# A change to a kernel

A Trainium2 kernel in Tile. Each change is traced through the code before it is run; then its result is given, and at the end why.

## The inputs

From the reference program:

~~~python
D_MODEL = 1024
BATCH = 1
SEQ = 512
DEPTH = 1
HEAD_DIM = 64
SB_HEADS = 8
SW_HEADS = 8
SW_KV_HEADS = 2
SW_GROUP = SW_HEADS // SW_KV_HEADS
WINDOW = 128
BLOCK = 128
D_FF = 4 * D_MODEL
PLE_DIM = 256
N_BUCKETS = 32
MAX_DISTANCE = 128
EPS = 1e-6
SB_W = SB_HEADS * HEAD_DIM
SW_QW = SW_HEADS * HEAD_DIM
SW_KVW = SW_KV_HEADS * HEAD_DIM
IN_COLS = 3 * SB_W + SW_QW + 2 * SW_KVW + 2 * D_MODEL
kernel_name = "stick_breaking_swa_sink_hybrid_block"
_first_inputs = setup_inputs
_narrow_inputs = setup_inputs
_drawn_inputs = setup_inputs
def setup_inputs(seed: int = 0) -> dict:
    key = jax.random.key(seed)
    ks = jax.random.split(key, 20)
    f32 = jnp.float32
    def nrm(k, shape, fan_in):
        return jax.random.normal(k, shape, f32) * (fan_in ** -0.5)
    return {
        "x": jax.random.normal(ks[0], (BATCH, SEQ, D_MODEL), f32),
        "p": jax.random.normal(ks[1], (DEPTH, BATCH, SEQ, PLE_DIM), f32),
        "w_in": nrm(ks[2], (DEPTH, D_MODEL, IN_COLS), D_MODEL),
        "w_up_a": nrm(ks[3], (DEPTH, SB_W, D_MODEL), SB_W),
        "w_up_b": nrm(ks[4], (DEPTH, SW_QW, D_MODEL), SW_QW),
        "w_o": nrm(ks[5], (DEPTH, D_MODEL, D_MODEL), D_MODEL),
        "w_ff1": nrm(ks[6], (DEPTH, D_MODEL, D_FF), D_MODEL),
        "w_ff2": nrm(ks[7], (DEPTH, D_FF, D_MODEL), D_FF),
        "w_pe": nrm(ks[8], (DEPTH, PLE_DIM, D_MODEL), PLE_DIM),
        "w_pg": nrm(ks[9], (DEPTH, D_MODEL, D_MODEL), D_MODEL),
        "g_mix": 1.0 + 0.01 * jax.random.normal(ks[10], (DEPTH, D_MODEL), f32),
        "g_mlp": 1.0 + 0.01 * jax.random.normal(ks[11], (DEPTH, D_MODEL), f32),
        "g_pe": 1.0 + 0.01 * jax.random.normal(ks[12], (DEPTH, D_MODEL), f32),
        "g_final": 1.0 + 0.01 * jax.random.normal(ks[13], (D_MODEL,), f32),
        "sinks": 0.5 * jax.random.normal(ks[14], (DEPTH, SW_HEADS), f32),
        "rel_bias": 0.5 * jax.random.normal(ks[15], (N_BUCKETS, SW_HEADS), f32),
    }
def setup_inputs(seed=0):
    import zlib
    import numpy as np
    out = dict(_first_inputs(seed))
    spreads = {}
    factors = {}
    for name, (base, spread) in spreads.items():
        noise = np.random.default_rng([zlib.crc32(name.encode()), seed]).standard_normal(out[name].shape)
        drawn = base * np.exp(spread * noise) if base else spread * noise
        out[name] = __import__('jax').numpy.asarray(drawn.astype(out[name].dtype))
    for name, factor in factors.items():
        out[name] = (out[name] * factor).astype(out[name].dtype)
    return out
def setup_inputs(seed=0):
    out = dict(_narrow_inputs(seed))
    wider = {'g_mix': 12.0, 'g_mlp': 7.61, 'g_pe': 12.0, 'g_final': 6.2, 'sinks': 12.0}
    for name, times in wider.items():
        mean = out[name].mean()
        out[name] = (mean + times * (out[name] - mean)).astype(out[name].dtype)
    return out
def setup_inputs(seed=0):
    import zlib
    import numpy as np
    out = dict(_drawn_inputs(seed))
    spreads = {}
    factors = {'g_pe': 3.916}
    for name, (base, spread) in spreads.items():
        noise = np.random.default_rng([zlib.crc32(name.encode()), seed]).standard_normal(out[name].shape)
        drawn = base * np.exp(spread * noise) if base else spread * noise
        out[name] = __import__('jax').numpy.asarray(drawn.astype(out[name].dtype))
    for name, factor in factors.items():
        out[name] = (out[name] * factor).astype(out[name].dtype)
    return out
~~~

## The kernel

This version passes the check below.

~~~python
import math
from contextlib import ExitStack
import numpy as np
import concourse.bass as bass
import concourse.tile as tile
from concourse import mybir
from concourse.masks import make_identity
from concourse._compat import with_exitstack
F32 = mybir.dt.float32
F32R = mybir.dt.float32r
I32 = mybir.dt.int32
AF = mybir.ActivationFunctionType
ALU = mybir.AluOpType
P = 128
S = 512
D = 1024
HD = 64
DFF = 4096
PLE = 256
NT = S // P
KD = D // P
U = 1024
EPS = 1e-6
NEG = -1.0e30
QS = HD ** -0.5
N_BUCKETS = 32
MAX_DISTANCE = 128
WARM = 12
FIRST = 3
FOUR = ("p", "p", "z", "z")
QA, KA, VA, QB, KB, VB, GA, GB = 0, 512, 1024, 1536, 2048, 2176, 2304, 3328
SB_OFF = {3: 0, 2: 512, 0: 896, 1: 1024}
SB_W = 1280
@with_exitstack
def trunk(ctx, tc, xT_in, pT_in, w_in, w_up_a, w_up_b, w_o, w_ff1, w_ff2, w_pe, w_pg, g_final, pack, scratch, out):
    nc = tc.nc
    cpool = ctx.enter_context(tc.tile_pool(name="cpool", bufs=1))
    wpool = ctx.enter_context(tc.tile_pool(name="wpool", bufs=1))
    spool = ctx.enter_context(tc.tile_pool(name="spool", bufs=1))
    bpool = ctx.enter_context(tc.tile_pool(name="bpool", bufs=2))
    apool = ctx.enter_context(tc.tile_pool(name="apool", bufs=4))
    tpool = ctx.enter_context(tc.tile_pool(name="tpool", bufs=4))
    pspool = ctx.enter_context(tc.tile_pool(name="pspool", bufs=1, space=bass.MemoryType.PSUM))
    slots = {"h": 16, "x": 8, "a": 8, "qk": 12, "w": 12, "t": 4}
    banks = {"p": 3, "z": 2, "at": 2, "o": 1}
    every = ["p", "p", "p", "z", "z", "at", "at", "o"]
    def f32(ap):
        return ap.bitcast(F32)
    def slot(name, tag, dt=F32):
        return spool.tile([P, S], dt, tag=tag, name=name, bufs=slots[tag])
    def pair(name, tag):
        return slot(name + "h", tag, F32R), slot(name + "l", tag, F32R)
    def big(name, i):
        return bpool.tile([P, 2048], F32R, tag=f"big{i}", name=name, bufs=2)
    def small(name, n):
        return tpool.tile([P, n], F32, tag=f"t{n}", name=name)
    def bank(name, tag="p"):
        return pspool.tile([P, S], F32, tag=tag, name=name, bufs=banks[tag])
    def split(hi, lo, src, g=None):
        if g is None:
            nc.scalar.copy(hi, src)
            nc.vector.tensor_tensor(lo, src, f32(hi), op=ALU.subtract)
        else:
            nc.scalar.activation(hi, src, AF.Copy, scale=g)
            nc.vector.scalar_tensor_tensor(lo, src, g, f32(hi), op0=ALU.mult, op1=ALU.subtract)
    count = [0]
    def unit(src, n, dest=None):
        count[0] += 1
        i = count[0]
        raw = wpool.tile([P, U], F32, tag="raw", name=f"wr{i}", bufs=4)
        nc.sync.dma_start(raw, src)
        hi, lo = dest or [wpool.tile([P, U], F32R, tag=f"w{e}", name=f"w{e}{i}", bufs=3) for e in ("hi", "lo")]
        split(hi, lo, raw)
        return [b.rearrange("p (k c) -> p k c", c=n) for b in (hi, lo)]
    def mm3(ps, ahi, alo, bhi, blo, start, stop):
        nc.tensor.matmul(ps, ahi, bhi, start=start, stop=False)
        nc.tensor.matmul(ps, ahi, blo, start=False, stop=False)
        nc.tensor.matmul(ps, alo, bhi, start=False, stop=stop)
    def columns(ps, w, acts, c=0, start=True, stop=True):
        whi, wlo = w
        n = len(acts)
        for k, (hi, lo) in enumerate(acts):
            mm3(ps, whi[:, k, c:c + P], wlo[:, k, c:c + P], hi, lo, start and k == 0, stop and k == n - 1)
    def rsqrt(name, v, n):
        y = small(name + "y", n)
        t = small(name + "t", n)
        w = small(name + "w", n)
        ts, tt = nc.vector.tensor_scalar, nc.vector.tensor_tensor
        def residue():
            if n == 1:
                nc.vector.scalar_tensor_tensor(w, y, v, y, op0=ALU.mult, op1=ALU.mult)
            else:
                tt(w, y, y, op=ALU.mult)
                tt(w, w, v, op=ALU.mult)
        ts(y.bitcast(I32), v.bitcast(I32), -0.5, 0x5F1FFFF9, op0=ALU.mult, op1=ALU.add)
        residue()
        ts(t, w, -0.703952253, 0.703952253 * 2.38924456, op0=ALU.mult, op1=ALU.add)
        tt(y, y, t, op=ALU.mult)
        residue()
        ts(t, w, 0.375, -1.25, op0=ALU.mult, op1=ALU.add)
        if n == 1:
            ts(t, t, w, 1.875, op0=ALU.mult, op1=ALU.add)
        else:
            tt(t, t, w, op=ALU.mult)
            ts(t, t, 1.875, None, op0=ALU.add)
        tt(y, y, t, op=ALU.mult)
        return y
    def rsqrt_mean(name, ss, n):
        v = small(name + "v", n)
        nc.vector.tensor_scalar(v, ss, 1.0 / D, EPS, op0=ALU.mult, op1=ALU.add)
        return rsqrt(name, v, n)
    ident = cpool.tile([P, P], F32, name="ident")
    ones = cpool.tile([P, P], F32, name="ones")
    nc.vector.memset(ones, 1.0)
    warm = small("warm", 1)
    nc.scalar.activation(warm, ones[:, 0:1], AF.Exp)
    wps = bank("warm", "o")
    for i in range(WARM):
        nc.tensor.matmul(wps[:, :P], ones, ones, start=True, stop=True)
    pk = cpool.tile([P, 168], F32, name="pk")
    nc.scalar.dma_start(pk, pack)
    sink = pk[:, 24:32]
    def gcol(i, k):
        return pk[:, 8 * i + k:8 * i + k + 1]
    make_identity(nc, ident)
    def row_bcast(name, r):
        d = slot(name + "d", "t")
        for t in range(NT):
            nc.vector.tensor_scalar(d[:, t * P:(t + 1) * P], ident, r[:, t:t + 1], None, op0=ALU.mult)
        ps = bank(name + "ps", "o")
        nc.tensor.matmul(ps, ones, d, start=True, stop=True)
        rb = cpool.tile([P, S], F32, tag="rb", name=name)
        nc.vector.tensor_copy(rb, ps)
        return rb
    def mean_rsqrt(name, accs):
        ps = bank(name + "ss", "o")
        for t in range(NT):
            for i, acc in enumerate(accs):
                nc.tensor.matmul(ps[:, 2 * t:2 * t + 1], acc[:, t * P:(t + 1) * P], ones[:, 0:1],
                                 start=(i == 0), stop=(i == len(accs) - 1))
        return rsqrt_mean(name, ps.rearrange("p (a b) -> p a b", b=2)[:, 0:4, 0], 4)
    xk = [slot(f"xk{k}", "x") for k in range(KD)]
    h1 = [pair(f"h1_{k}", "h") for k in range(KD)]
    with tc.manual_schedule(engines={mybir.EngineType.Activation, mybir.EngineType.DVE}):
        wk = unit(w_in[0], P)
        for k in range(KD):
            if k == FIRST:
                wv = unit(w_in[1], P)
            nc.sync.dma_start(xk[k], xT_in[k * P:(k + 1) * P, :])
            split(*h1[k], xk[k], gcol(0, k))
        wq0 = unit(w_in[2], P)
        sq = []
        for k in range(KD):
            sq.append(slot(f"s1sq{k}", "w"))
            nc.scalar.activation(sq[k], xk[k], AF.Square)
            if k % 4:
                e = nc.gpsimd if k < 4 else nc.vector
                e.tensor_tensor(sq[k // 4 * 4], sq[k // 4 * 4], sq[k], op=ALU.add)
        wq1 = unit(w_in[3], P)
        r1 = cpool.tile([P, 4], F32, name="r1")
        nc.vector.tensor_copy(r1, mean_rsqrt("r1", [sq[0], sq[4]]))
        rb = row_bcast("rb1", r1)
    kps = bank("kb")
    columns(kps, wk, h1)
    vps = bank("vb")
    columns(vps, wv, h1)
    qps = []
    for i in range(4):
        qps.append(bank(f"qb{i}", ("p", "z", "z", "at")[i]))
        columns(qps[i], (wq0, wq1)[i] if i < 2 else unit(w_in[2 + i], P), h1)
    bps = bank("bps", "o")
    nc.tensor.matmul(bps[:8, :P], pk[:N_BUCKETS, 160:168], pk[:N_BUCKETS, 32:160], start=True, stop=True)
    cvec = slot("cvec", "w")[:8]
    nc.gpsimd.memset(cvec, NEG)
    nc.vector.tensor_copy(cvec[:, P - 1:2 * P - 1], bps[:8, :P])
    nc.gpsimd.dma_start(scratch, cvec)
    hank = []
    for i in range(4):
        h = slot(f"hank{i}", "a").rearrange("p (a b) -> p a b", a=2)
        nc.gpsimd.dma_start(h, bass.AP(scratch.tensor, scratch.offset + 2 * i * S, [[1, P], [S, 2], [1, 256]]))
        hank.append(h)
    def scaled(t, ps, row):
        nc.vector.tensor_tensor(t, ps, row, op=ALU.mult)
        return t
    def q_stack(name, ps, tag):
        t = scaled(slot(name + "t", "t"), ps, rb)
        e = slot(name + "e", tag, F32R)
        o = slot(name + "o", tag, F32R)
        nc.scalar.mul(e[0:64], t[0:64], QS)
        nc.scalar.mul(o[64:128], t[64:128], QS)
        nc.vector.scalar_tensor_tensor(e[64:128], t[0:64], QS, f32(e[0:64]), op0=ALU.mult, op1=ALU.subtract)
        nc.vector.scalar_tensor_tensor(o[0:64], t[64:128], QS, f32(o[64:128]), op0=ALU.mult, op1=ALU.subtract)
        return e, o
    def k_dup(name, ps, tag):
        t = scaled(slot(name + "t", "t"), ps, rb)
        e = slot(name + "e", tag, F32R)
        o = slot(name + "o", tag, F32R)
        nc.scalar.copy(e[0:64], t[0:64])
        nc.scalar.copy(o[64:128], t[64:128])
        nc.scalar.copy(e[64:128], t[0:64])
        nc.scalar.copy(o[0:64], t[64:128])
        return t, e, o
    t, kbe, kbo = k_dup("kb", kps, "a")
    kle = slot("kble", "a", F32R)
    klo = slot("kblo", "a", F32R)
    for a, b in ((0, 64), (64, 128)):
        nc.vector.tensor_tensor(kle[a:b], t[0:64], f32(kbe[0:64]), op=ALU.subtract)
        nc.vector.tensor_tensor(klo[a:b], t[64:128], f32(kbo[64:128]), op=ALU.subtract)
    kb_hi, kb_lo = (kbe, kbo), (kle, klo)
    t = scaled(slot("vbt", "t"), vps, rb)
    ps = bank("vbT", "o")
    for i in range(NT):
        nc.tensor.transpose(ps[:, i * P:(i + 1) * P], t[:, i * P:(i + 1) * P], ident)
    ps = ps.rearrange("p (s c) -> p s c", s=NT)
    vb = cpool.tile([P, NT, 2, 2, HD], F32R, tag="vb", name="vb")
    for kv in range(2):
        src = ps[:, :, kv * HD:(kv + 1) * HD]
        split(vb[:, :, kv, kv, :], vb[:, :, kv, 1 - kv, :], src)
    qb = []
    for i in range(4):
        qb += q_stack(f"qb{i}", qps[i], "x")
    va2 = [big(f"va{i}", 0).rearrange("p (s a b c d) -> p s a b c d", s=2, a=4, b=2, c=2) for i in range(2)]
    va = [va2[t // 2][:, t % 2] for t in range(NT)]
    ob_hi = big("ob_hi", 1)
    ob_lo = big("ob_lo", 1)
    def sliding(n):
        nk = 256 if n else 128
        per = S // nk
        k0 = (n - 1) * P if n else 0
        m = small(f"m{n}", 8)
        acc = small(f"acc{n}", 8)
        e_of = {}
        for kv in range(2):
            s = apool.tile([P, SB_W], F32, tag="sb", name=f"s{n}_{kv}")
            for h0 in range(4 * kv, 4 * kv + 4, per):
                ps = bank(f"z{n}_{h0}", "z")
                for h in range(h0, h0 + per):
                    c = (h - h0) * nk
                    lhs = qb[h][:, n * P:(n + 1) * P]
                    nc.tensor.matmul(ps[:, c:c + nk], lhs, kb_hi[kv][:, k0:k0 + nk], start=True, stop=False)
                    nc.tensor.matmul(ps[:, c:c + nk], lhs, kb_lo[kv][:, k0:k0 + nk], start=False, stop=True)
                for h in range(h0, h0 + per):
                    c = (h - h0) * nk
                    e_of[h] = s[:, (h % 4) * nk:(h % 4 + 1) * nk]
                    nc.vector.tensor_tensor_reduce(
                        e_of[h], ps[:, c:c + nk], hank[h // 2][:, h % 2, nk - 1::-1], 1.0, sink[:, h:h + 1],
                        ALU.add, ALU.max, accum_out=m[:, h:h + 1])
        neg = small(f"neg{n}", 8)
        nc.vector.tensor_scalar(neg, m, -1.0, None, op0=ALU.mult)
        es = small(f"es{n}", 8)
        nc.vector.tensor_tensor(es, sink, neg, op=ALU.add)
        nc.scalar.activation(es, es, AF.Exp)
        for h in range(8):
            nc.scalar.activation(e_of[h], e_of[h], AF.Exp, bias=neg[:, h:h + 1], accum_out=acc[:, h:h + 1])
        nc.vector.tensor_tensor(acc, acc, es, op=ALU.add)
        rd = small(f"rd{n}", 8)
        nc.vector.reciprocal(rd, acc)
        for h in range(8):
            nc.scalar.mul(e_of[h], e_of[h], rd[:, h:h + 1])
        ob32 = slot(f"ob32_{n}", "w")
        for kv in range(2):
            po = bank(f"o{n}_{kv}", "o")
            nb = nk // P
            for b in range(nb):
                pt = bank(f"pt{n}_{kv}_{b}", "at")
                for g in range(4):
                    nc.tensor.transpose(pt[:, g * P:(g + 1) * P], e_of[kv * 4 + g][:, b * P:(b + 1) * P], ident)
                hi, lo = pair(f"pT{n}_{kv}_{b}", "w")
                split(hi, lo, pt)
                lhs = vb[:, n - nb + 1 + b, kv, :, :]
                nc.tensor.matmul(po, lhs, hi, start=(b == 0), stop=False)
                nc.tensor.matmul(po, lhs, lo, start=False, stop=(b == nb - 1))
            a, o = kv * HD, (1 - kv) * HD
            tmp = slot(f"otmp{n}_{kv}", "w")
            nc.scalar.copy(tmp[a:a + HD], po[o:o + HD])
            nc.vector.tensor_tensor(ob32[a:a + HD], po[a:a + HD], tmp[a:a + HD], op=ALU.add)
        v = ob32.rearrange("p (g t) -> p g t", g=4)
        dst = [b.rearrange("p (g t) -> p g t", g=4)[:, :, n * P:(n + 1) * P] for b in (ob_hi, ob_lo)]
        split(*dst, v)
    ob = [(ob_hi[:, g * S:(g + 1) * S], ob_lo[:, g * S:(g + 1) * S]) for g in range(4)]
    def values():
        for c in range(2):
            w = [unit(w_in[6 + 2 * c + i], 256) for i in range(2)]
            ps = [bank(f"va{c}{i}") for i in range(2)]
            for t in range(NT):
                cols = slice(t * P, (t + 1) * P)
                dst = ps[t // 2][:, t % 2 * 256:(t % 2 + 1) * 256]
                for k in range(KD):
                    whi, wlo = [b[:, k % 4, :] for b in w[k // 4]]
                    hi, lo = h1[k]
                    mm3(dst, hi[:, cols], lo[:, cols], whi, wlo, k == 0, k == KD - 1)
            for t in range(NT):
                src = ps[t // 2][:, t % 2 * 256:(t % 2 + 1) * 256].rearrange("p (a b d) -> p a b d", a=2, b=2)
                dst = va[t][:, 2 * c:2 * c + 2]
                for par in range(2):
                    split(dst[:, :, par, par, :], dst[:, :, par, 1 - par, :], src[:, :, par, :], r1[:, t:t + 1])
    qk = {}
    def project(pr):
        ps = bank(f"qa{pr}")
        columns(ps, unit(w_in[10 + 2 * pr], P), h1)
        q2 = q_stack(f"qa{pr}", ps, "qk")
        ps = bank(f"ka{pr}")
        columns(ps, unit(w_in[11 + 2 * pr], P), h1)
        t, *k2 = k_dup(f"ka{pr}", ps, "qk")
        kl = [slot(f"ka{pr}l{par}", "qk", F32R) for par in range(2)]
        for par in range(2):
            a = par * HD
            for b in (0, HD):
                nc.vector.tensor_tensor(kl[par][b:b + HD], t[a:a + HD], f32(k2[par][a:a + HD]), op=ALU.subtract)
        qk[pr] = (q2, k2, kl)
    oa = []
    def breaking(pr):
        q2, k2, kl = qk[pr]
        o32 = slot(f"oa32_{pr}", "w")
        for par in range(2):
            h = 2 * pr + par
            a, o = par * HD, (1 - par) * HD
            q, k, kb = q2[par], k2[par], kl[par]
            beta = apool.tile([P, SB_W], F32, tag="sb", name=f"beta{h}")
            keep = apool.tile([P, SB_W], F32, tag="sb", name=f"keep{h}")
            for tiles in ((3,), (2, 0), (1,)):
                ps = bank(f"sz{h}_{tiles[0]}", "z")
                c = 0
                for i in tiles:
                    w = P * (i + 1)
                    cols = slice(i * P, (i + 1) * P)
                    nc.tensor.matmul(ps[:, c:c + w], q[:, cols], k[:, :w], start=True, stop=False)
                    nc.tensor.matmul(ps[:, c:c + w], q[:, cols], kb[:, :w], start=False, stop=True)
                    c += w
                c0 = SB_OFF[tiles[0]]
                nc.scalar.activation(keep[:, c0:c0 + c], ps[:, :c], AF.Sigmoid, scale=-1.0)
                nc.scalar.activation(beta[:, c0:c0 + c], ps[:, :c], AF.Sigmoid)
            for tl, fill in ((keep, 1.0), (beta, 0.0)):
                three = bass.AP(tl.tensor, tl[:, 384:512].offset, [list(tl.ap[0]), [384, 3], [1, P]])
                nc.gpsimd.affine_select(out=three, in_=three, pattern=[[0, 3], [-1, P]], compare_op=ALU.is_gt,
                                        fill=fill, base=0, channel_multiplier=1)
                one = tl[:, 896:1024]
                nc.gpsimd.affine_select(out=one, in_=one, pattern=[[-1, P]], compare_op=ALU.is_gt,
                                        fill=fill, base=0, channel_multiplier=1)
            for i in range(NT):
                c0, w = SB_OFF[i], P * (i + 1)
                rev = keep[:, c0:c0 + w][:, ::-1]
                nc.vector.tensor_tensor_scan(rev, rev, rev, 1.0, op0=ALU.mult, op1=ALU.min)
            nc.vector.tensor_tensor(beta[:, :SB_W - 1], beta[:, :SB_W - 1], keep[:, 1:], op=ALU.mult)
            po = bank(f"so{h}", "o")
            at = {}
            for group in ((0,), (1, 3), (2,)):
                pt = bank(f"at{h}_{group[0]}", "at")
                hi, lo = pair(f"aT{h}_{group[0]}", "w")
                c = 0
                for j in group:
                    at[j] = (hi, lo, c)
                    for i in range(j, NT):
                        c0 = SB_OFF[i] + j * P
                        nc.tensor.transpose(pt[:, c:c + P], beta[:, c0:c0 + P], ident)
                        c += P
                split(hi[:, :c], lo[:, :c], pt[:, :c])
            for j in range(NT):
                hi, lo, c = at[j]
                w = S - j * P
                lhs = va[j][:, pr, par, :, :]
                nc.tensor.matmul(po[:, j * P:], lhs, hi[:, c:c + w], start=(j == 0), stop=False)
                nc.tensor.matmul(po[:, j * P:], lhs, lo[:, c:c + w], start=False, stop=(j == NT - 1))
            tmp = slot(f"satmp{h}", "w")
            nc.scalar.copy(tmp[a:a + HD], po[o:o + HD])
            nc.vector.tensor_tensor(o32[a:a + HD], po[a:a + HD], tmp[a:a + HD], op=ALU.add)
        o2 = pair(f"oa{pr}", "a")
        split(*o2, o32)
        oa.append(o2)
    gate = {}
    def gates(name, i):
        for m in (2 * i, 2 * i + 1):
            ps = bank(f"{name}g{m}")
            columns(ps, unit(w_in[(18 if name == "a" else 26) + m], P), h1)
            g = scaled(slot(f"{name}t{m}", "x" if name == "b" else "t"), ps, rb)
            nc.scalar.activation(g, g, AF.Sigmoid)
            gate[name, m] = g
    def outputs(name, i):
        w = unit((w_up_a if name == "a" else w_up_b)[i], 256)
        for j in range(2):
            m = 2 * i + j
            g = gate[name, m]
            ps = bank(f"{name}y{m}")
            columns(ps, w, oa if name == "a" else ob, j * P)
            nc.vector.tensor_tensor(g, g, ps, op=ALU.mult)
    sliding(0)
    sliding(1)
    sliding(2)
    values()
    project(0)
    sliding(3)
    breaking(0)
    for pr in range(1, 4):
        project(pr)
        breaking(pr)
    for i in range(4):
        gates("b", i)
    for i in range(4):
        outputs("b", i)
    merged = []
    mg = []
    for i in range(4):
        if i % 2 == 0:
            mg.append([big(f"mg{i}{e}", i // 2) for e in range(2)])
        if i == 0:
            gates("a", 0)
            gates("a", 1)
        elif i > 1:
            gates("a", i)
        outputs("a", i)
        for j in range(2):
            m = 2 * i + j
            g = gate["a", m]
            nc.vector.tensor_tensor(g, g, gate["b", m], op=ALU.add)
            merged.append([b[:, (m % 4) * S:(m % 4 + 1) * S] for b in mg[-1]])
            split(*merged[m], g)
    pT = []
    for k in range(2):
        t = slot(f"pt{k}", "t")
        nc.sync.dma_start(t, pT_in[k * P:(k + 1) * P, :])
        pT.append(pair(f"pT{k}", "w"))
        split(*pT[k], t)
    pe = [[slot(f"pe{t}{j}", "a") for j in range(2)] for t in range(NT)]
    def embed(j):
        whi, wlo = unit(w_pe[j], S)
        ps = [bank(f"pe{j}_{t}", FOUR[t]) for t in range(NT)]
        for k in range(2):
            for t in range(NT):
                cols = slice(t * P, (t + 1) * P)
                mm3(ps[t], pT[k][0][:, cols], pT[k][1][:, cols], whi[:, k, :], wlo[:, k, :], k == 0, k == 1)
        for t in range(NT):
            nc.scalar.copy(pe[t][j], ps[t])
    xT = [slot(f"x1_{m}", "x") for m in range(KD)]
    h2 = []
    sq = []
    for m in range(KD):
        if m in (2, 4):
            embed(m // 2 - 1)
        nc.sync.dma_start(xT[m], xT_in[m * P:(m + 1) * P, :])
        ps = bank(f"wo{m}")
        columns(ps, unit(w_o[m], P), merged)
        nc.vector.tensor_tensor(xT[m], xT[m], ps, op=ALU.add)
        h2.append(pair(f"h2_{m}", "h"))
        split(*h2[m], xT[m], gcol(1, m))
        sq.append(slot(f"s2sq{m}", "w"))
        nc.scalar.activation(sq[m], xT[m], AF.Square)
        if m:
            nc.gpsimd.tensor_tensor(sq[0], sq[0], sq[m], op=ALU.add)
    rb2 = row_bcast("rb2", mean_rsqrt("r2", [sq[0]]))
    for f in range(2):
        u = []
        ub = [big(f"ub{f}_{i}", i // 2) for i in range(4)]
        for m in range(16):
            ps = bank(f"f{f}_{m}", every[m % 8])
            columns(ps, unit(w_ff1[16 * f + m], P), h2)
            t = scaled(slot(f"ft{f}_{m}", "t"), ps, rb2)
            nc.vector.scalar_tensor_tensor(t, t, 0.0, t, op0=ALU.max, op1=ALU.mult)
            if m < 8:
                u.append(pair(f"u{f}_{m}", "qk" if m < 6 else "w"))
            else:
                i = m - 8
                u.append([ub[2 * (i // 4) + e][:, (i % 4) * S:(i % 4 + 1) * S] for e in range(2)])
            split(*u[-1], t)
        for m in range(KD):
            ps = bank(f"y{f}_{m}", every[m % 8])
            for kk in range(2):
                columns(ps, unit(w_ff2[(f * KD + m) * 2 + kk], P), u[8 * kk:8 * kk + 8], 0, kk == 0, kk == 1)
            nc.vector.tensor_tensor(xT[m], xT[m], ps, op=ALU.add)
    h3 = []
    for m in range(KD):
        h3.append(pair(f"h3_{m}", "h"))
        split(*h3[m], xT[m], gcol(2, m))
    gf = cpool.tile([P, D], F32, tag="vb", name="gf")
    nc.sync.dma_start(gf, bass.AP(g_final.tensor, g_final.offset, [[0, P], [1, D]]))
    x2 = [apool.tile([P, D], F32, tag="sb", name=f"x2_{t}") for t in range(NT)]
    ss = small("ss3", 4)
    for j in range(2):
        for t in range(NT):
            ps = bank(f"x2p{t}{j}", "at")
            for k in range(4):
                nc.tensor.transpose(ps[:, k * P:(k + 1) * P], xT[4 * j + k][:, t * P:(t + 1) * P], ident)
            nc.vector.tensor_copy(x2[t][:, j * S:(j + 1) * S], ps)
    for t in range(NT):
        junk = bpool.tile([P, D], F32, tag="big0", name=f"junc{t}")
        nc.scalar.activation(junk, x2[t], AF.Square, accum_out=ss[:, t:t + 1])
    r3 = rsqrt_mean("r3", ss, 4)
    sums = [small(f"ssd{t}", 3) for t in range(NT)]
    def injected(t, ps, c0, n, part):
        cols = slice(c0, c0 + n)
        g = slot(f"pgs{t}_{part}", "t")[:, :n]
        nc.scalar.activation(g, ps, AF.Sigmoid, scale=r3[:, t:t + 1])
        nc.vector.tensor_tensor(g, g, pe[t][c0 // S][:, c0 % S:c0 % S + n], op=ALU.mult)
        dst = x2[t][:, cols]
        nc.vector.tensor_tensor(dst, dst, g, op=ALU.add)
        if t < NT - 1:
            nc.scalar.activation(g, dst, AF.Square, accum_out=sums[t][:, part:part + 1])
        else:
            nc.vector.tensor_tensor_reduce(g, dst, dst, 1.0 / D, sums[t][:, part - 1:part] if part else EPS,
                                           ALU.mult, ALU.add, accum_out=sums[t][:, part:part + 1])
        nc.gpsimd.tensor_tensor(dst, dst, gf[:, cols], op=ALU.mult)
    ps = [bank(f"pg0_{t}", FOUR[t]) for t in range(NT)]
    for c in range(4):
        whi, wlo = unit(w_pg[c], S)
        for k in range(2):
            hi, lo = h3[2 * c + k]
            for t in range(NT):
                cols = slice(t * P, (t + 1) * P)
                mm3(ps[t], hi[:, cols], lo[:, cols], whi[:, k], wlo[:, k], c == 0 and k == 0, c == 3 and k == 1)
    for t in range(NT):
        injected(t, ps[t], 0, S, 0)
    wl = [big(f"wpg{i}", i // 2) for i in range(4)]
    wlast = [unit(w_pg[4 + c], S, [wl[2 * (c // 2) + e][:, c % 2 * U:(c % 2 + 1) * U] for e in range(2)]) for c in range(4)]
    for t in range(NT):
        n = 2 if t == NT - 1 else 1
        w = S // n
        for i in range(n):
            ps = bank(f"pg1_{t}{i}", ("p", "z", "p", "at", "z")[t + i])
            for k in range(KD):
                hi, lo = h3[k]
                whi, wlo = [b[:, k % 2, i * w:(i + 1) * w] for b in wlast[k // 2]]
                mm3(ps[:, :w], hi[:, t * P:(t + 1) * P], lo[:, t * P:(t + 1) * P], whi, wlo, k == 0, k == KD - 1)
            injected(t, ps[:, :w], S + i * w, w, 1 + i)
        if n == 1:
            v = small(f"v4_{t}", 1)
            nc.vector.tensor_scalar(v, sums[t][:, 0:1], 1.0 / D, EPS, op0=ALU.mult, op1=ALU.add)
            nc.vector.tensor_scalar(v, sums[t][:, 1:2], 1.0 / D, v, op0=ALU.mult, op1=ALU.add)
        else:
            v = sums[t][:, 2:3]
        r4 = rsqrt(f"r4_{t}", v, 1)
        for j, e in enumerate((nc.sync, nc.scalar)):
            dst = x2[t][:, j * S:(j + 1) * S]
            if j == 0:
                nc.vector.tensor_scalar(dst, dst, r4[:, 0:1], None, op0=ALU.mult)
            else:
                nc.scalar.mul(dst, dst, r4[:, 0:1])
            e.dma_start(out[t * P:(t + 1) * P, j * S:(j + 1) * S], dst)
def _bucket_onehot():
    d = np.arange(P)
    exact = N_BUCKETS // 2
    df = np.maximum(d, 1).astype(np.float32)
    large = exact + (
        np.log(df / np.float32(exact)) / np.float32(math.log(MAX_DISTANCE / exact)) * np.float32(N_BUCKETS - exact)
    ).astype(np.int32)
    bucket = np.where(d < exact, d, np.minimum(large, N_BUCKETS - 1))
    hot = np.zeros((N_BUCKETS, P), np.float32)
    hot[bucket, d] = 1.0
    return hot
def _units(w, col0, ncols, k0=0, nk=None):
    nk = nk or w.shape[0] // P - k0
    a = w[k0 * P:(k0 + nk) * P, col0:col0 + ncols]
    return a.reshape(nk, P, ncols).transpose(1, 0, 2).reshape(P, nk * ncols)
def _layout(x, p, w_in, w_up_a, w_up_b, w_o, w_ff1, w_ff2, w_pe, w_pg, g_mix, g_mlp, g_pe, g_final, sinks, rel_bias):
    pack = np.zeros((P, 168), np.float32)
    for i, g in enumerate((g_mix, g_mlp, g_pe)):
        pack[:, 8 * i:8 * i + 8] = g.reshape(KD, P).T
    pack[:, 24:32] = sinks.reshape(1, 8)
    pack[:N_BUCKETS, 32:160] = _bucket_onehot()
    pack[:N_BUCKETS, 160:168] = rel_bias
    w_in, w_up_a, w_up_b, w_o, w_ff1, w_ff2, w_pe, w_pg = [
        w.reshape(w.shape[-2:]) for w in (w_in, w_up_a, w_up_b, w_o, w_ff1, w_ff2, w_pe, w_pg)]
    ins = [(KB, P), (VB, P)] + [(QB + P * i, P) for i in range(4)]
    win = [_units(w_in, c, n) for c, n in ins]
    win += [_units(w_in, VA + 256 * c, 256, 4 * i, 4) for c in range(2) for i in range(2)]
    win += [_units(w_in, c + P * i, P) for i in range(4) for c in (QA, KA)]
    win += [_units(w_in, c + P * i, P) for c in (GA, GB) for i in range(KD)]
    heads = w_up_b.reshape(2, 4, HD, D).transpose(1, 0, 2, 3).reshape(4 * P, D)
    return {
        "xT": x.reshape(S, D).T,
        "pT": p.reshape(S, PLE).T,
        "w_in": np.stack(win),
        "w_up_a": np.stack([_units(w_up_a, 256 * i, 256) for i in range(4)]),
        "w_up_b": np.stack([_units(heads, 256 * i, 256) for i in range(4)]),
        "w_o": np.stack([_units(w_o, P * m, P) for m in range(KD)]),
        "w_ff1": np.stack([_units(w_ff1, P * m, P) for m in range(DFF // P)]),
        "w_ff2": np.stack([_units(w_ff2, P * m, P, 16 * f + 8 * k, 8) for f in range(2) for m in range(KD) for k in range(2)]),
        "w_pe": np.stack([_units(w_pe, S * j, S) for j in range(2)]),
        "w_pg": np.stack([_units(w_pg, S * j, S, 2 * c, 2) for j in range(2) for c in range(4)]),
        "g_final": g_final.reshape(D),
        "pack": pack,
    }
def kernel(**inputs):
    import concourse.bacc as _bacc
    import concourse.tile as _tile
    from concourse.bass_utils import run_bass_kernel_spmd as _run
    nc = _bacc.Bacc("TRN2", target_bir_lowering=False, num_devices=1, dynamic_dma_scratch_size=2048)
    arrays, args = {}, []
    for name, a in _layout(**{k: np.asarray(v) for k, v in inputs.items()}).items():
        arrays[f"in_{name}"] = np.ascontiguousarray(a)
        args.append(nc.dram_tensor(f"in_{name}", a.shape, F32, kind="ExternalInput").ap())
    args.append(nc.dram_tensor("bias_line", (8, S), F32, kind="Internal").ap())
    args.append(nc.dram_tensor("out", (S, D), F32, kind="ExternalOutput").ap())
    with _tile.TileContext(nc, schedule_with_timeline_sim=True) as tc:
        trunk(tc, *args)
    r = _run(nc, [arrays], core_ids=[0])
    return np.asarray(r.results[0]["out"]).reshape(1, S, D)
~~~

## The check

Each version is built for the chip and then run in the instruction-level simulator with its race detector on. The run must end, and the outputs must be finite and agree with the reference within bounds. A version can fail by a data race, a semaphore race, a deadlock, NaN or inf, wrong values, a read of memory that it has not written, or a refusal by the build. The simulator fills memory that was never written with NaN and refuses most reads of bytes that still belong to an earlier tile. Tile gives a tile its slot at its first write; tiles of one tag take their slots in the order in which the code first writes them, while other ready work may be reordered; a deadlock over slots is found when the kernel is built.

## Change 1, to the kernel above

~~~diff
--- before.py
+++ after.py
@@ -32,14 +32,16 @@
 SB_OFF = {3: 0, 2: 512, 0: 896, 1: 1024}
 SB_W = 1280
 @with_exitstack
-def trunk(ctx, tc, xT_in, pT_in, w_in, w_up_a, w_up_b, w_o, w_ff1, w_ff2, w_pe, w_pg, g_final, pack, scratch, out):
+def trunk(ctx, tc, xT_in, x_in, pT_in, w_in, w_up_a, w_up_b, w_o, w_ff1, w_ff2, w_pe, w_pg, g_final, pack, scratch, out):
     nc = tc.nc
     cpool = ctx.enter_context(tc.tile_pool(name="cpool", bufs=1))
     wpool = ctx.enter_context(tc.tile_pool(name="wpool", bufs=1))
-    spool = ctx.enter_context(tc.tile_pool(name="spool", bufs=1))
+    hpool = ctx.enter_context(tc.tile_pool(name="hpool", bufs=1))
     bpool = ctx.enter_context(tc.tile_pool(name="bpool", bufs=2))
-    apool = ctx.enter_context(tc.tile_pool(name="apool", bufs=4))
     tpool = ctx.enter_context(tc.tile_pool(name="tpool", bufs=4))
+    mixing = ExitStack()
+    spool = mixing.enter_context(tc.tile_pool(name="spool", bufs=1))
+    apool = mixing.enter_context(tc.tile_pool(name="apool", bufs=4))
     pspool = ctx.enter_context(tc.tile_pool(name="pspool", bufs=1, space=bass.MemoryType.PSUM))
     slots = {"h": 16, "x": 8, "a": 8, "qk": 12, "w": 12, "t": 4}
     banks = {"p": 3, "z": 2, "at": 2, "o": 1}
@@ -47,11 +49,11 @@
     def f32(ap):
         return ap.bitcast(F32)
     def slot(name, tag, dt=F32):
-        return spool.tile([P, S], dt, tag=tag, name=name, bufs=slots[tag])
+        return (hpool if tag in "hx" else spool).tile([P, S], dt, tag=tag, name=name, bufs=slots[tag])
     def pair(name, tag):
         return slot(name + "h", tag, F32R), slot(name + "l", tag, F32R)
-    def big(name, i):
-        return bpool.tile([P, 2048], F32R, tag=f"big{i}", name=name, bufs=2)
+    def big(name, i, dt=F32R):
+        return bpool.tile([P, 2048], dt, tag=f"big{i}", name=name, bufs=2)
     def small(name, n):
         return tpool.tile([P, n], F32, tag=f"t{n}", name=name)
     def bank(name, tag="p"):
@@ -414,98 +416,173 @@
             nc.vector.tensor_tensor(g, g, gate["b", m], op=ALU.add)
             merged.append([b[:, (m % 4) * S:(m % 4 + 1) * S] for b in mg[-1]])
             split(*merged[m], g)
-    pT = []
+    mixing.close()
+    fpool = ctx.enter_context(tc.tile_pool(name="fpool", bufs=1))
+    def plain(name):
+        return fpool.tile([P, U], F32, tag="raw", name=name, bufs=9)
+    def factor(name):
+        return [fpool.tile([P, U], F32R, tag=f"m{e}", name=f"m{e}{name}", bufs=3) for e in ("hi", "lo")]
+    def half(name, tag, n):
+        return fpool.tile([P, S], F32, tag=tag, name=name, bufs=n)
+    x2 = [[slot(f"x2_{t}{j}", "x") for j in range(2)] for t in range(NT)]
+    ss = [small(f"ss2_{j}", 4) for j in range(2)]
+    for j in range(2):
+        for t in range(NT):
+            nc.sync.dma_start(x2[t][j], x_in[t * P:(t + 1) * P, j * S:(j + 1) * S])
+        ps = [bank(f"wo{j}_{t}", (FOUR, ("at", "at", "o", "p"))[j][t]) for t in range(NT)]
+        for c in range(4):
+            whi, wlo = unit(w_o[4 * j + c], S)
+            for k in range(2):
+                hi, lo = merged[2 * c + k]
+                for t in range(NT):
+                    cols = slice(t * P, (t + 1) * P)
+                    mm3(ps[t], hi[:, cols], lo[:, cols], whi[:, k], wlo[:, k], c == 0 and k == 0, c == 3 and k == 1)
+        for t in range(NT):
+            nc.vector.tensor_tensor(x2[t][j], x2[t][j], ps[t], op=ALU.add)
+            junk = half(f"junk{j}{t}", "e", 4)
+            nc.scalar.activation(junk, x2[t][j], AF.Square, accum_out=ss[j][:, t:t + 1])
+    nc.vector.tensor_tensor(ss[0], ss[0], ss[1], op=ALU.add)
+    r2 = rsqrt_mean("r2", ss[0], 4)
+    xn = [plain(f"xn{t}") for t in range(NT)]
+    for t in range(NT):
+        nc.scalar.mul(xn[t][:, :S], x2[t][0], r2[:, t:t + 1])
+        nc.vector.tensor_scalar(xn[t][:, S:], x2[t][1], r2[:, t:t + 1], None, op0=ALU.mult)
+    pT = plain("pT").rearrange("p (k c) -> p k c", k=2)
     for k in range(2):
-        t = slot(f"pt{k}", "t")
-        nc.sync.dma_start(t, pT_in[k * P:(k + 1) * P, :])
-        pT.append(pair(f"pT{k}", "w"))
-        split(*pT[k], t)
-    pe = [[slot(f"pe{t}{j}", "a") for j in range(2)] for t in range(NT)]
-    def embed(j):
+        nc.sync.dma_start(pT[:, k], pT_in[k * P:(k + 1) * P, :])
+    phl = [b.rearrange("p (k c) -> p k c", k=2) for b in factor("pT")]
+    split(*phl, pT)
+    pe = [[half(f"pe{t}{j}", "pe", 8) for j in range(2)] for t in range(NT)]
+    for j in range(2):
         whi, wlo = unit(w_pe[j], S)
         ps = [bank(f"pe{j}_{t}", FOUR[t]) for t in range(NT)]
         for k in range(2):
             for t in range(NT):
                 cols = slice(t * P, (t + 1) * P)
-                mm3(ps[t], pT[k][0][:, cols], pT[k][1][:, cols], whi[:, k, :], wlo[:, k, :], k == 0, k == 1)
+                mm3(ps[t], phl[0][:, k, cols], phl[1][:, k, cols], whi[:, k, :], wlo[:, k, :], k == 0, k == 1)
         for t in range(NT):
             nc.scalar.copy(pe[t][j], ps[t])
-    xT = [slot(f"x1_{m}", "x") for m in range(KD)]
-    h2 = []
-    sq = []
-    for m in range(KD):
-        if m in (2, 4):
-            embed(m // 2 - 1)
-        nc.sync.dma_start(xT[m], xT_in[m * P:(m + 1) * P, :])
-        ps = bank(f"wo{m}")
-        columns(ps, unit(w_o[m], P), merged)
-        nc.vector.tensor_tensor(xT[m], xT[m], ps, op=ALU.add)
-        h2.append(pair(f"h2_{m}", "h"))
-        split(*h2[m], xT[m], gcol(1, m))
-        sq.append(slot(f"s2sq{m}", "w"))
-        nc.scalar.activation(sq[m], xT[m], AF.Square)
-        if m:
-            nc.gpsimd.tensor_tensor(sq[0], sq[0], sq[m], op=ALU.add)
-    rb2 = row_bcast("rb2", mean_rsqrt("r2", [sq[0]]))
-    for f in range(2):
-        u = []
-        ub = [big(f"ub{f}_{i}", i // 2) for i in range(4)]
-        for m in range(16):
-            ps = bank(f"f{f}_{m}", every[m % 8])
-            columns(ps, unit(w_ff1[16 * f + m], P), h2)
-            t = scaled(slot(f"ft{f}_{m}", "t"), ps, rb2)
-            nc.vector.scalar_tensor_tensor(t, t, 0.0, t, op0=ALU.max, op1=ALU.mult)
-            if m < 8:
-                u.append(pair(f"u{f}_{m}", "qk" if m < 6 else "w"))
+    h2 = [pair(f"h2_{k}", "h") for k in range(KD)]
+    for k in range(KD):
+        ps = bank(f"h2p{k}", every[k])
+        for t in range(NT):
+            nc.tensor.transpose(ps[:, t * P:(t + 1) * P], xn[t][:, k * P:(k + 1) * P], ident)
+        split(*h2[k], ps, gcol(1, k))
+    both = [half(f"both{t}", "e", 4) for t in range(2)]
+    tt = nc.vector.tensor_tensor
+    def products(q, ua, ub):
+        a11, a21 = [ua[:, :, i * 256:(i + 1) * 256] for i in range(2)]
+        a12, a22 = [ub[:, :, i * 256:(i + 1) * 256] for i in range(2)]
+        b11, b12, b21, b22, t3 = [[None] * 2 for _ in range(5)]
+        def load(name, c, kh, jh):
+            b = plain(f"{name}_{q}{c}")
+            nc.sync.dma_start(b, w_ff2[((q * 2 + kh) * 2 + jh) * 2 + c])
+            return b
+        for c in range(2):
+            b11[c], b12[c], b22[c] = load("b11", c, 0, 0), load("b12", c, 0, 1), load("b22", c, 1, 1)
+            t3[c] = plain(f"t3_{q}{c}")
+            tt(t3[c], b22[c], b12[c], op=ALU.subtract)
+            tt(b12[c], b12[c], b11[c], op=ALU.subtract)
+        t1, t2 = b12, b11
+        def area(name, tags):
+            return [bank(f"{name}{q}_{i}", tags[i]) for i in range(2)]
+        def product(name, a, b, ps, start, stop):
+            m = [x.rearrange("p (k c) -> p k c", k=4) for x in factor(f"{name}{q}")]
+            split(*m, a)
+            for c in range(2):
+                count[0] += 1
+                w = [wpool.tile([P, U], F32R, tag=f"w{e}", name=f"w{e}{count[0]}", bufs=3) for e in ("hi", "lo")]
+                split(*w, b[c])
+                whi, wlo = [x.rearrange("p (k c) -> p k c", k=2) for x in w]
+                for k in range(2):
+                    for i in range(2):
+                        cols = slice(i * P, (i + 1) * P)
+                        mm3(ps[i], m[0][:, 2 * c + k, cols], m[1][:, 2 * c + k, cols], whi[:, k], wlo[:, k],
+                            start and c == 0 and k == 0, stop and c == 1 and k == 1)
+        def onto(ps, i, j):
+            for t in range(2):
+                tt(x2[2 * i + t][j], x2[2 * i + t][j], ps[t], op=ALU.add)
+        def mix(name, x, y, op):
+            s = fpool.tile([P, U], F32, tag="s", name=f"{name}_{q}", bufs=2).rearrange("p (k c) -> p k c", k=4)
+            tt(s, x, y, op=op)
+            return s
+        pa, pc, pb = area("pa", ("z", "z")), area("pc", ("at", "at")), area("pb", ("o", "p"))
+        product("p1", a11, b11, pa, True, True)
+        for c in range(2):
+            tt(t2[c], t3[c], b11[c], op=ALU.add)
+            b21[c] = load("b21", c, 1, 0)
+        s1 = mix("s1", a21, a22, ALU.add)
+        s2 = mix("s2", s1, a11, ALU.subtract)
+        product("p6", s2, t2, pc, True, True)
+        for t in range(2):
+            if q == 0:
+                nc.scalar.copy(both[t], pa[t])
             else:
-                i = m - 8
-                u.append([ub[2 * (i // 4) + e][:, (i % 4) * S:(i % 4 + 1) * S] for e in range(2)])
-            split(*u[-1], t)
-        for m in range(KD):
-            ps = bank(f"y{f}_{m}", every[m % 8])
-            for kk in range(2):
-                columns(ps, unit(w_ff2[(f * KD + m) * 2 + kk], P), u[8 * kk:8 * kk + 8], 0, kk == 0, kk == 1)
-            nc.vector.tensor_tensor(xT[m], xT[m], ps, op=ALU.add)
-    h3 = []
-    for m in range(KD):
-        h3.append(pair(f"h3_{m}", "h"))
-        split(*h3[m], xT[m], gcol(2, m))
+                tt(both[t], both[t], pa[t], op=ALU.add)
+        product("p7", mix("s3", a11, a21, ALU.subtract), t3, pb, True, True)
+        onto(pc, 1, 0)
+        product("p5", s1, t1, pc, False, True)
+        onto(pb, 1, 1)
+        product("p2", a12, b21, pa, False, True)
+        onto(pc, 1, 1)
+        t4 = b21
+        for c in range(2):
+            tt(t4[c], b21[c], t2[c], op=ALU.subtract)
+        product("p3", mix("s4", a12, s2, ALU.subtract), b22, pc, False, True)
+        onto(pa, 0, 0)
+        if q == 3:
+            for i, j in ((0, 1), (1, 0), (1, 1)):
+                onto(both, i, j)
+        product("p4", a22, t4, pb, False, True)
+        onto(pc, 0, 1)
+        onto(pb, 1, 0)
+    for q in range(4):
+        uu = [big(f"u{q}{i}", i, F32).rearrange("p (k c) -> p k c", k=4) for i in range(2)]
+        for m in range(8):
+            ps = bank(f"f{q}_{m}")
+            columns(ps, unit(w_ff1[8 * q + m], P), h2)
+            u = uu[m // 4][:, m % 4]
+            nc.scalar.activation(u, ps, AF.Relu)
+            tt(u, u, ps, op=ALU.mult)
+        products(q, *uu)
     gf = cpool.tile([P, D], F32, tag="vb", name="gf")
     nc.sync.dma_start(gf, bass.AP(g_final.tensor, g_final.offset, [[0, P], [1, D]]))
-    x2 = [apool.tile([P, D], F32, tag="sb", name=f"x2_{t}") for t in range(NT)]
-    ss = small("ss3", 4)
-    for j in range(2):
-        for t in range(NT):
-            ps = bank(f"x2p{t}{j}", "at")
-            for k in range(4):
-                nc.tensor.transpose(ps[:, k * P:(k + 1) * P], xT[4 * j + k][:, t * P:(t + 1) * P], ident)
-            nc.vector.tensor_copy(x2[t][:, j * S:(j + 1) * S], ps)
-    for t in range(NT):
-        junk = bpool.tile([P, D], F32, tag="big0", name=f"junc{t}")
-        nc.scalar.activation(junk, x2[t], AF.Square, accum_out=ss[:, t:t + 1])
-    r3 = rsqrt_mean("r3", ss, 4)
+    h3 = [pair(f"h3_{k}", "h") for k in range(KD)]
+    turn = (4, 5, 6, 7, 0, 1, 2, 3)
+    for n, k in enumerate(turn):
+        ps = bank(f"h3p{k}", every[n])
+        for t in range(NT):
+            nc.tensor.transpose(ps[:, t * P:(t + 1) * P], x2[t][k // 4][:, k % 4 * P:(k % 4 + 1) * P], ident)
+        split(*h3[k], ps, gcol(2, k))
+    ss = [small(f"ss3_{j}", 4) for j in range(2)]
+    for j in (1, 0):
+        for t in range(NT):
+            junk = half(f"junc{j}{t}", "e", 4)
+            nc.scalar.activation(junk, x2[t][j], AF.Square, accum_out=ss[j][:, t:t + 1])
+    nc.vector.tensor_tensor(ss[0], ss[0], ss[1], op=ALU.add)
+    r3 = rsqrt_mean("r3", ss[0], 4)
     sums = [small(f"ssd{t}", 3) for t in range(NT)]
     def injected(t, ps, c0, n, part):
-        cols = slice(c0, c0 + n)
-        g = slot(f"pgs{t}_{part}", "t")[:, :n]
+        j, c = divmod(c0, S)
+        g = half(f"pgs{t}_{part}", "e", 4)[:, :n]
         nc.scalar.activation(g, ps, AF.Sigmoid, scale=r3[:, t:t + 1])
-        nc.vector.tensor_tensor(g, g, pe[t][c0 // S][:, c0 % S:c0 % S + n], op=ALU.mult)
-        dst = x2[t][:, cols]
+        nc.vector.tensor_tensor(g, g, pe[t][j][:, c:c + n], op=ALU.mult)
+        dst = x2[t][j][:, c:c + n]
         nc.vector.tensor_tensor(dst, dst, g, op=ALU.add)
         if t < NT - 1:
             nc.scalar.activation(g, dst, AF.Square, accum_out=sums[t][:, part:part + 1])
         else:
             nc.vector.tensor_tensor_reduce(g, dst, dst, 1.0 / D, sums[t][:, part - 1:part] if part else EPS,
                                            ALU.mult, ALU.add, accum_out=sums[t][:, part:part + 1])
-        nc.gpsimd.tensor_tensor(dst, dst, gf[:, cols], op=ALU.mult)
+        nc.gpsimd.tensor_tensor(dst, dst, gf[:, c0:c0 + n], op=ALU.mult)
     ps = [bank(f"pg0_{t}", FOUR[t]) for t in range(NT)]
-    for c in range(4):
+    for n, c in enumerate((2, 3, 0, 1)):
         whi, wlo = unit(w_pg[c], S)
         for k in range(2):
             hi, lo = h3[2 * c + k]
             for t in range(NT):
                 cols = slice(t * P, (t + 1) * P)
-                mm3(ps[t], hi[:, cols], lo[:, cols], whi[:, k], wlo[:, k], c == 0 and k == 0, c == 3 and k == 1)
+                mm3(ps[t], hi[:, cols], lo[:, cols], whi[:, k], wlo[:, k], n == 0 and k == 0, n == 3 and k == 1)
     for t in range(NT):
         injected(t, ps[t], 0, S, 0)
     wl = [big(f"wpg{i}", i // 2) for i in range(4)]
@@ -528,7 +605,7 @@
             v = sums[t][:, 2:3]
         r4 = rsqrt(f"r4_{t}", v, 1)
         for j, e in enumerate((nc.sync, nc.scalar)):
-            dst = x2[t][:, j * S:(j + 1) * S]
+            dst = x2[t][j]
             if j == 0:
                 nc.vector.tensor_scalar(dst, dst, r4[:, 0:1], None, op0=ALU.mult)
             else:
@@ -566,13 +643,15 @@
     heads = w_up_b.reshape(2, 4, HD, D).transpose(1, 0, 2, 3).reshape(4 * P, D)
     return {
         "xT": x.reshape(S, D).T,
+        "x": x.reshape(S, D),
         "pT": p.reshape(S, PLE).T,
         "w_in": np.stack(win),
         "w_up_a": np.stack([_units(w_up_a, 256 * i, 256) for i in range(4)]),
         "w_up_b": np.stack([_units(heads, 256 * i, 256) for i in range(4)]),
-        "w_o": np.stack([_units(w_o, P * m, P) for m in range(KD)]),
+        "w_o": np.stack([_units(w_o, S * j, S, 2 * c, 2) for j in range(2) for c in range(4)]),
         "w_ff1": np.stack([_units(w_ff1, P * m, P) for m in range(DFF // P)]),
-        "w_ff2": np.stack([_units(w_ff2, P * m, P, 16 * f + 8 * k, 8) for f in range(2) for m in range(KD) for k in range(2)]),
+        "w_ff2": np.stack([_units(w_ff2, S * j, S, 8 * q + 4 * k + 2 * c, 2)
+                           for q in range(4) for k in range(2) for j in range(2) for c in range(2)]),
         "w_pe": np.stack([_units(w_pe, S * j, S) for j in range(2)]),
         "w_pg": np.stack([_units(w_pg, S * j, S, 2 * c, 2) for j in range(2) for c in range(4)]),
         "g_final": g_final.reshape(D),
~~~

### Trace

1. Hunks.
- Pools: `x_in` is added. Tags `h` and `x` move to `hpool`. `spool` and `apool` close at `mixing.close()`. `big` takes a dtype.
- `fpool` gets tags `raw`(9), `mhi`/`mlo`(3), `e`(4), `pe`(8), `s`(2).
- `w_o` becomes token-major into `x2[t][j]`, on banks p,p,z,z then at,at,o,p. `r2`, `xn`, `pT` and `pe` follow, and `h2` is made by transposes.
- FF2 becomes a seven-product scheme on `pa`(z,z), `pc`(at,at), `pb`(o,p), plus `both`.
- `h3`, `ss3`, `injected`, the pg0 order and the store are reindexed. The host lays out `x`, `w_o` and `w_ff2` anew.

2. SBUF space, KiB per partition. The mixing phase keeps the same tags as before: 32+16 in `hpool`, 72 in `spool`, 20 in `apool`. The late phase drops 92 and adds `fpool`: 36+24+8+16+8 = 92. In bytes both are 94208, so the peak equals that of the passing code. `spool` and `apool` are the last SBUF pools opened, and only the PSUM pool is opened after them.

3. Does anything read a `mixing` tile after the close? `merged` lives in `bpool`. `rb` is no longer used. `gate["b"]` (tag `x`, `hpool`) is last read in the merge. `tag in "hx"` is false for "a", "qk", "w" and "t". No `spool` tile is named later.

4. Indices.
- `w_o[4*j+c]` holds columns `S*j` and k-tiles `2c, 2c+1`, matching `merged[2*c+k]`. The output is [tokens, 512] and is added to `x2[t][j]`.
- `xn = x2*r2`, transposed, times `gcol(1,k)` gives the normalised `h2`.
- Relu followed by `u*ps` gives relu².
- The `w_ff2` index `((q*2+kh)*2+jh)*2+c` matches the loop order q,k,j,c, with k-tiles `8q+4kh+2c`.
- `ua` holds k-tiles 0-3 and `ub` holds 4-7. `a11`/`a21` are tokens 0-255/256-511 of `ua`.

5. Algebra.
- T1=B12−B11, T3=B22−B12 (written before `b12` is overwritten), T2=T3+B11.
- `t2` overwrites `b11` after the `p1` split has read it, which is a tracked dependency.
- `t4` = B21−T2.
- P1=A11B11, P6=(A21+A22−A11)T2, P7=(A11−A21)T3, P5=(A21+A22)T1, P2=A12B21, P3=(A12−S2)B22, P4=A22·t4.
- C11 += pa = P1+P2.
- C12 += pc = P6+P5+P3, plus `both` (sum of P1).
- C21 += P6, then pb = P7+P4, plus P1.
- C22 += P7, then P6+P5, plus P1.
- With scalars, C21: P1+P6+P7+P4 = A11B11 + (A21+A22−A11)(B22−B12+B11) + (A11−A21)(B22−B12) + A22(B21−B22+B12−B11) = A21B11+A22B21. This is correct, and C12 and C22 are the Winograd forms.

6. PSUM accumulation across reads. Does `start=False` in p5, p2, p3 and p4 still add?
- The Trainium skill, PSUM, states that `last_mm` has no effect, that engine reads leave the bits alone, and that a synchronised mid-group read is allowed.
- Each `ps[i]` is a whole bank [128,512] with one `start` at `c == 0 and k == 0`. No other group shares it.
- Program order puts `both += pa` before p2, `onto(pc,1,0)` before p5, and `onto(pb,1,1)` before p4.
- `onto(pc,1,1)` sits between p5 and p3. `onto(pa,0,0)` follows p2. Each read sees the intended partial sum.

7. `raw` slots (9).
- `xn0-3` and `pT` take five slots, and all are freed once `h2` and `phl` are made.
- In `products`, b11, b12, b22 and t3 over c=0,1 take 8 slots. `b21[0]` is the ninth and `b21[1]` needs a tenth.
- The lifetimes are: b11/t2 until `t4` (after p2), b12 until p5, t3 until the p7 split (and the `t2` op), b22 until p3.
- `b21[1]` therefore waits for `t3[0]`, released by the p7 weight split, which is later in the program.
- Is that a cycle? p6 needs s2, t2, `whi`/`wlo` slots and `pc`. p7 needs s3, t3 and `pb`. None of these needs `b21[1]`.

8. Continuing step 7 on the weight tags. `whi`/`wlo` tiles are first written in program order: p1 c0, c1, p6, p7, p5, p2. Of these, only p2 c1 needs `b21[1]`, and it comes after p7. The sync queue's next `raw` writes belong to q+1. The `ff1` units of q+1 take `whi` slots only after p4. Their `wpool` raw tiles (4) merely wait. Tile assigns a slot at first write and may reorder other ready work, so this wait resolves.

9. `s` slots (2). The writes are s1, s2, s3, s4 in order.
- s1 is read by `s2` and by the p5 split `split(*m, a)`.
- s2 is read by the p6 split and by `mix("s4", a12, s2, ...)`.
- s3 is written before p7 and needs a slot while s1 and s2 are both live. s2 is freed only by s4, which follows s3 in tag order. So s3 needs s1 freed, meaning the p5 factor split must be done.

10. Can the p5 factor split run before p7's?
- It writes `mhip5`/`mlop5` in tags `mhi`/`mlo`. The code writes these tags in the order pT, p1, p6, p7, p5.
- Tiles of one tag are first written in program order, so `mhip5` comes after `mhip7`.
- `mhip7` is written by `nc.scalar.copy(hi, src)` with src = s3.
- The chain is: s3 waits for the release of s1, s1 waits for the `mhip5` write, `mhip5` waits for the `mhip7` write, and `mhip7` waits for s3.
- The other exit fails too. s2 is released by s4, and s4 needs a slot and comes after s3.
- This is a cycle at q=0, independent of timing. The three `mhi` buffers do not help, since order and not count is what blocks.

11. Remaining places.
- `e` slots (4): the junk tiles free at once. `both0/1` live until q=3, with no other `e` tile in between.
- Banks: `pb[1]` holds one p bank, and the ff1 banks of q+1 use the other two.
- `big0`/`big1` (2 each): `mg` is freed after `w_o`, and `u{q}{i}` alternates.
- Operands: every `tt` has at most one PSUM input, and no new GpSimd op touches PSUM.
- `ss2`/`ss3` columns are all written before the add. Tag `t4` holds ss0, ss1, v, then y, t, w. `ss[1]` frees after the add and `ss[0]` after v, which leaves v, y, t, w as four. For `r3`, `r2y` is already freed after `xn`.
- The pg0 start and stop flags follow `n`, which is correct.

12. Weighing. Space, indices, algebra and PSUM flags close. The `raw` shortage of step 7 resolves by reordering. The `s` shortage does not. With `bufs=2`, s1 (until p5) and s2 (until s4) are live when s3 is written, and the only release runs through a `mhi` write ordered behind one that needs s3. This holds on every schedule and should be found when the kernel is built, before any value is computed. The forecast is a deadlock over slots.

Verdict before the run: it deadlocks (chance of passing: 5 in 100).

### Result

The version deadlocked.

~~~text
DeadlockException: Deadlock detected!
Tile wr79_4094 (needed by I-4095, InstDMACopy from kernel.py::73) is waiting for a slot of tag 'raw' of pool 'wpool' (bufs=4); all of that tag's slots are held by wr75_3962, wr76_3995, wr77_4028, wr78_4061.
Tile s3_0_3761 (needed by I-3762, InstTensorTensor from kernel.py::507) is waiting for a slot of tag 's' of pool 'fpool' (bufs=2); all of that tag's slots are held by s1_0_3719, s2_0_3721.
Tile whi68_3821 (needed by I-3823, InstTensorCopy from kernel.py::63) is waiting for a slot of tag 'whi' of pool 'wpool' (bufs=3); all of that tag's slots are held by whi65_3767, whi66_3783, whi67_3805.
Tile b22_10_4229 (needed by I-4230, InstDMACopy from kernel.py::479) is waiting for a slot of tag 'raw' of pool 'fpool' (bufs=9); all of that tag's slots are held by b11_00_3653, b11_01_3662, b11_10_4225, b12_01_3664, b12_10_4227, b21_00_3714, b21_01_3717, b22_00_3657, b22_01_3666.
If the tiles on a line above must be live at the same time, raise bufs= for their tag or give some of them another tag.
  line 671, in kernel: with _tile.TileContext(nc, schedule_with_timeline_sim=True) as tc:
~~~

## Trying a fix

Steps 9 and 10 found it: `s3_0_3761` waits on tag `s` (bufs=2), held by `s1_0_3719` and `s2_0_3721`; the other three lines are queues behind it. Running `p5` before `p7` releases s1 without the 4 KiB of a third buffer.

~~~diff
--- before.py
+++ after.py
@@ -520,7 +520,7 @@
             else:
                 tt(both[t], both[t], pa[t], op=ALU.add)
-        product("p7", mix("s3", a11, a21, ALU.subtract), t3, pb, True, True)
         onto(pc, 1, 0)
         product("p5", s1, t1, pc, False, True)
+        product("p7", mix("s3", a11, a21, ALU.subtract), t3, pb, True, True)
         onto(pb, 1, 1)
         product("p2", a12, b21, pa, False, True)
~~~

The `p5` split now precedes `s3` in every tag, so s1's slot passes to s3, and the `p7` split frees it for s4. `onto(pc, 1, 0)` still reads P6 before `p5` adds to it. `b21[1]`, the tenth `raw` tile, can take the slot of `b12[0]` after the `p5` weight split. No space is added. What remains is a later fault that the deadlock hid, in values or tag order; a pass is likely. Chance of passing: 87 in 100.

The patched version stopped with an error in the simulator.

~~~text
RuntimeError: I-3771: start=False matmul into pc0_0_3673 outside an open accumulation group in that PSUM bank (none started, already stopped, or the data belongs to another group): missing start=True?
~~~

### A second try, on top of the first

The slot deadlock is gone, and a second fault that it hid shows. `I-3771` is a `start=False` matmul into `pc0_0_3673`, the first `pc` bank at q=0. `p6` opened its group there and closed it with stop True; `p5`, the next product on `pc`, passes start False, so it continues a stopped group. Step 6 relied on the chip's written-bits and missed the simulator's group rule. `p2` on `pa`, `p3` on `pc` and `p4` on `pb` repeat the slip. This repair gives every product a whole group and adds each to all its outputs. Leaving groups open would make VectorE and ScalarE read unstopped ones, which no printed result shows the simulator accepting.

~~~diff
--- before.py
+++ after.py
@@ -520,19 +520,22 @@
             else:
                 tt(both[t], both[t], pa[t], op=ALU.add)
-        onto(pc, 1, 0)
-        product("p5", s1, t1, pc, False, True)
+        for i, j in ((0, 1), (1, 0), (1, 1)):
+            onto(pc, i, j)
+        product("p5", s1, t1, pc, True, True)
         product("p7", mix("s3", a11, a21, ALU.subtract), t3, pb, True, True)
+        onto(pb, 1, 0)
         onto(pb, 1, 1)
-        product("p2", a12, b21, pa, False, True)
+        product("p2", a12, b21, pa, True, True)
+        onto(pc, 0, 1)
         onto(pc, 1, 1)
         t4 = b21
         for c in range(2):
             tt(t4[c], b21[c], t2[c], op=ALU.subtract)
-        product("p3", mix("s4", a12, s2, ALU.subtract), b22, pc, False, True)
+        product("p3", mix("s4", a12, s2, ALU.subtract), b22, pc, True, True)
         onto(pa, 0, 0)
         if q == 3:
-            for i, j in ((0, 1), (1, 0), (1, 1)):
+            for i, j in ((0, 0), (0, 1), (1, 0), (1, 1)):
                 onto(both, i, j)
-        product("p4", a22, t4, pb, False, True)
+        product("p4", a22, t4, pb, True, True)
         onto(pc, 0, 1)
         onto(pb, 1, 0)
~~~

Each product now starts and stops its own group, and a restart waits for the tracked reads of the previous result. The sums close: C11 is P1+P2, C12 is P1+P6+P5+P3, C21 is P1+P6+P7+P4 and C22 is P1+P6+P7+P5, with P1 coming from `both` at q=3. Tiles, tags and space are unchanged. The extra fp32 additions bring little rounding. The remaining risk is a wrong index or bound that no run has reached yet. Chance of passing: 87 in 100.

The patched version passed the check.

The run confirms the two patches together; the patched version was not run on a chip. They cure both faults for the check, seven products kept. Given up are the carry of partial sums in PSUM, with ten `onto` calls per q outside the q=3 block where six stood, and `p7` being written ahead of `p5`. The restarts for `p2`, `p3` and `p4` were not tested alone: the second message names a `pc` bank only. Leaving the groups open was not tried, so whole groups are one repair and not shown to be the only one.

## Why change 1 failed

Slots: the rule comes from the check as stated, that tiles of one tag are first written in code order. A release that lies behind a write needing the blocked tile can never come if no other slot of the tag can come free. Step 10 found the link. Before the change there was no `s` tag; the second feed-forward matmul kept no sums of activations.

Groups: a second fault lay behind the first. By the second message, the simulator refuses, in this kernel, a `start=False` matmul in a bank whose group has already stopped. Before the change, a sum carried over two `columns` calls set stop only in the last, by `kk == 0, kk == 1`, and was read after that.

That rule is the checker's. The Trainium skill, PSUM, states that the stop flag has no observable effect and that engine reads leave the written-bits alone, so on a chip the later products of the first try, which builds, would still add. For the groups only the checker objects, so the second patch answers the check and mends nothing there that a chip would meet.

On a chip. The build stops while the instructions are being ordered, so no program exists and nothing reaches a chip.

The trace in hindsight. Steps 9 and 10 decided the deadlock and hold. The first message settles the `raw` doubt of steps 7 and 8: `b21_01` is among the nine holders and no `t3` tile of q=0 is, so that wait resolved; the blocked `b22_10` belongs to q=1.

The `mhi` order in step 10 rests on the stated rule, and the message does not print it; moving `p5` ahead of `p7` removed the deadlock, which supports it.

Step 6 argued from the chip's bits alone, and step 12 counted the PSUM flags as closed. For the check that was false: the second run stopped at a `start=False` matmul into `pc0_0_3673`. The patched version passed with whole groups, which also bears out the sums of step 5 within the bounds.

To carry over. When a change adds temporaries under a tag, list each tile's first write and last read in code order. If a new tile needs a slot whose release comes from a later line, check whether that line waits, through its operands or through the write order of any tag, on a write that needs the new tile. For accumulation, test the start and stop flags against the checker's group rule as well as the chip's bits.
